# A change to a kernel

A Trainium2 kernel in raw Bass. Each change is traced through the code before it is run; then its result is given, and at the end why.

## The inputs

From the reference program:

~~~python
D_MODEL = 1024
BATCH = 1
SEQ = 128
DEPTH = 1
DEC_BATCH = 1
DEC_SEQ = 512
PAST_LEN = 128
GRID_W = 64
N_HEADS = 6
HEAD_DIM = 64
V_DIM = 2 * HEAD_DIM
ATTN_QK_WIDTH = N_HEADS * 2 * HEAD_DIM
ATTN_V_WIDTH = N_HEADS * V_DIM
N_FOURIER_GROUPS = 4
FOURIER_GROUP_DIM = 64
FOURIER_WIDTH = N_FOURIER_GROUPS * FOURIER_GROUP_DIM
IN_WIDTH = 2 * ATTN_QK_WIDTH + ATTN_V_WIDTH + FOURIER_WIDTH + 2 * D_MODEL
N_EXPERTS = 16
CAPACITY_FACTOR = 2
D_FF = 2816
ROPE_THETA = 10000.0
Q_BLOCK = 128
EPS = 1e-6
SUBLN_EPS = 1e-5
N_MOD = 6
kernel_name = 'hybrid_diffusion_diffattn_fnet_ec'
_drawn_inputs = setup_inputs
def setup_inputs(seed: int = 0) -> dict:
    key = jax.random.key(seed)
    ks = jax.random.split(key, 32)
    f32 = jnp.float32
    nrm = lambda k, shape, s: jax.random.normal(k, shape, f32) * s
    return {
        'x_prompt': nrm(ks[0], (BATCH, SEQ, D_MODEL), 1.0),
        'x_sample': nrm(ks[1], (DEC_BATCH, DEC_SEQ, D_MODEL), 1.0),
        'c': nrm(ks[2], (DEC_BATCH, D_MODEL), 1.0),
        'cache_k': nrm(ks[3], (DEC_BATCH, DEPTH, N_HEADS, PAST_LEN, 2 * HEAD_DIM), 1.0),
        'cache_v': nrm(ks[4], (DEC_BATCH, DEPTH, N_HEADS, PAST_LEN, V_DIM), 1.0),
        'c_ctx': nrm(ks[5], (D_MODEL,), 1.0),
        'w_mod': nrm(ks[6], (DEPTH, D_MODEL, N_MOD * D_MODEL), 0.5 * D_MODEL ** -0.5),
        'b_mod': nrm(ks[7], (DEPTH, N_MOD * D_MODEL), 0.02),
        'g_pre_mix': 1.0 + nrm(ks[8], (DEPTH, D_MODEL), 0.02),
        'g_post_mix': 1.0 + nrm(ks[9], (DEPTH, D_MODEL), 0.02),
        'g_pre_ffn': 1.0 + nrm(ks[10], (DEPTH, D_MODEL), 0.02),
        'g_post_ffn': 1.0 + nrm(ks[11], (DEPTH, D_MODEL), 0.02),
        'w_in': nrm(ks[12], (DEPTH, D_MODEL, IN_WIDTH), D_MODEL ** -0.5),
        'lam_q1': nrm(ks[13], (DEPTH, HEAD_DIM), 0.1),
        'lam_k1': nrm(ks[14], (DEPTH, HEAD_DIM), 0.1),
        'lam_q2': nrm(ks[15], (DEPTH, HEAD_DIM), 0.1),
        'lam_k2': nrm(ks[16], (DEPTH, HEAD_DIM), 0.1),
        'g_subln': 1.0 + nrm(ks[17], (DEPTH, V_DIM), 0.02),
        'w_proj_attn': nrm(ks[18], (DEPTH, ATTN_V_WIDTH, D_MODEL), ATTN_V_WIDTH ** -0.5),
        'w_proj_fourier': nrm(ks[19], (DEPTH, FOURIER_WIDTH, D_MODEL), FOURIER_WIDTH ** -0.5),
        'w_out': nrm(ks[20], (DEPTH, D_MODEL, D_MODEL), D_MODEL ** -0.5),
        'w_router': nrm(ks[21], (DEPTH, D_MODEL, N_EXPERTS), D_MODEL ** -0.5),
        'w_gate': nrm(ks[22], (DEPTH, N_EXPERTS, D_MODEL, D_FF), D_MODEL ** -0.5),
        'w_up': nrm(ks[23], (DEPTH, N_EXPERTS, D_MODEL, D_FF), D_MODEL ** -0.5),
        'w_down': nrm(ks[24], (DEPTH, N_EXPERTS, D_FF, D_MODEL), D_FF ** -0.5),
    }
def setup_inputs(seed=0):
    import zlib
    import numpy as np
    out = dict(_drawn_inputs(seed))
    spreads = {}
    factors = {'g_post_ffn': 8.0, 'lam_k1': 2.902, 'lam_k2': 2.874, 'g_subln': 3.295}
    for name, (base, spread) in spreads.items():
        noise = np.random.default_rng([zlib.crc32(name.encode()), seed]).standard_normal(out[name].shape)
        drawn = base * np.exp(spread * noise) if base else spread * noise
        out[name] = __import__('jax').numpy.asarray(drawn.astype(out[name].dtype))
    for name, factor in factors.items():
        out[name] = (out[name] * factor).astype(out[name].dtype)
    return out
~~~

## The kernel

This version passes the check below. Parts that the changes do not touch are left out, as marked.

~~~python
from contextlib import ExitStack
import math
import numpy as np
import concourse.bass as bass
from concourse import mybir
F32 = mybir.dt.float32
F32R = mybir.dt.float32r
U32 = mybir.dt.uint32
I32 = mybir.dt.int32
ALU = mybir.AluOpType
ACT = mybir.ActivationFunctionType
AXX = mybir.AxisListType.X
P = 128
D = 1024
KD = D // P
# ... lines 16 to 18 left out
NT = TOK // P
NL = LAT // P
# ... lines 21 to 23 left out
HALF = QKV // 2
FW = 256
FD = 64
KEYS = P + LAT + CTX
E_ = 16
# ... lines 29 to 34 stand in the diff
NMOD = 6
GRID_W = 64
LAM_INIT = 0.8 - 0.6 * math.exp(-0.3 * 0)
EPS = 1e-6
SUB_EPS = 1e-5
GUR = 11
DR = 11
WB = 3
NITEM = H * NT
SB0 = 16512
def constants():
    tok = np.arange(LAT)
    half = DH // 4
    fr = 10000.0 ** (-np.arange(half) / half)
    ang = np.stack([np.outer(tok // GRID_W, fr), np.outer(tok % GRID_W, fr)], 1)
    cos = np.repeat(np.cos(ang)[:, :, None, :], 2, 2)
    sin = np.stack([-np.sin(ang), np.sin(ang)], 2)
    rope = np.stack([cos.reshape(LAT, DH), sin.reshape(LAT, DH)], 1)
    def dft(n):
        a = 2 * np.pi * (np.outer(np.arange(n), np.arange(n)) % n) / n
        return np.cos(a), np.sin(a)
    def seq(n):
        c, s = dft(n)
        return np.stack([c, s], 1) / math.sqrt(n * FD)
# ... lines 59 to 67 stand in the diff
            return nc.alloc_sbuf_tensor_at(name, shape, dt, offset=SB0 + off)
        def sem(name):
            return ctx.enter_context(nc.semaphore(name))
# ... lines 71 to 77 stand in the diff
        x1 = at("x1", RING, [P, NT, D])
        E0 = RING + NT * D * 4
        zero = at("zero", 0, [P, D])
# ... lines 81 to 119 left out
        on = [at(f"on{i}", M0 + 12800 + 512 * i, [P, P]) for i in range(2)]
# ... lines 121 to 125 left out
        nl = at("nl", M0 + 15104, [P, NITEM])
        oss = at("oss", M0 + 15360, [P, NITEM])
        ort = at("ort", M0 + 15616, [P, NITEM])
# ... lines 129 to 140 stand in the diff
        topv = at("topv", E0 + 24576, [E_, CT])
        topi = at("topi", E0 + 24896, [E_, CT], U32)
        topf = at("topf", E0 + 25216, [E_, CT])
        S0 = [E0 + 53248]
        def small(name, shape, dt=F32):
            off = S0[0]
            S0[0] += (int(np.prod(shape[1:])) * 4 + 31) // 32 * 32
            return at(name, off, shape, dt)
        ident = small("ident", [P, P])
        w_r = small("w_r", [P, KD, E_])
# ... lines 151 to 164 left out
        idxT = small("idxT", [CT, E_], I32)
        gT = small("gT", [CT, E_])
        idx_g, idx_s = small("idx_g", [CT, 1], I32), small("idx_s", [CT, 1], I32)
# ... lines 168 to 182 left out
        z_done, z_act, z_dve = sem("z_done"), sem("z_act"), sem("z_dve")
        t_done, t_ev = sem("t_done"), sem("t_ev")
        nk_stored, nv_stored = sem("nk_stored"), sem("nv_stored")
        g_done, g_ev, fm_done, fm_ev = sem("g_done"), sem("g_ev"), sem("fm_done"), sem("fm_ev")
        s_done, negm_ready, p_ready, a_ready = sem("s_done"), sem("negm_ready"), sem("p_ready"), sem("a_ready")
        aT_done, aT_ev, pv_done, o_sq, on_ready, oT_done, oT_ev = (
            sem(n) for n in ("aT_done", "aT_ev", "pv_done", "o_sq", "on_ready", "oT_done", "oT_ev"))
        mg_done, sig_done, mg_ev = sem("mg_done"), sem("sig_done"), sem("mg_ev")
        gg_done, gg_ev = sem("gg_done"), sem("gg_ev")
        y_done, y_sq, y_used, x1_ready, x1_sq, x2_ready, x2_T = (
            sem(n) for n in ("y_done", "y_sq", "y_used", "x1_ready", "x1_sq", "x2_ready", "x2_T"))
        h2_a, h2_v, lg_done, lneg_ready, lexp_ready, aff_ready, affT_done, affT_used = (
            sem(n) for n in ("h2_a", "h2_v", "lg_done", "lneg_ready", "lexp_ready", "aff_ready", "affT_done", "affT_used"))
        x2_stored = [sem(f"x2_stored{i}") for i in range(2)]
        top_ready, topT_done, idx_ready = sem("top_ready"), sem("topT_done"), sem("idx_ready")
        w_hi_ready, w_lo_ready, w_used = sem("w_hi_ready"), sem("w_lo_ready"), sem("w_used")
        x_hi_ready = sem("x_hi_ready")
        hT_hi_ready, hT_lo_ready = sem("hT_hi_ready"), sem("hT_lo_ready")
        mixer_gone, router_gone = sem("mixer_gone"), sem("router_gone")
        gu_ld = [sem(f"gu_ld{i}") for i in range(GUR)]
        d_ld = [sem(f"d_ld{i}") for i in range(DR)]
        idxg_set, idxs_set, gathered, scattered = (
            sem(n) for n in ("idxg_set", "idxs_set", "gathered", "scattered"))
        pool_turn = sem("pool_turn")
        xeT_done, xeT_ev, sil_ready, hid_ready, hidT_done, yr_ready = (
            sem(n) for n in ("xeT_done", "xeT_ev", "sil_ready", "hid_ready", "hidT_done", "yr_ready"))
        ld_fin = [sem(f"ld_fin{t}") for t in range(NT)]
        gg2_done, gg2_ev, f_sq, f_ready, out_stored = (
            sem(n) for n in ("gg2_done", "gg2_ev", "f_sq", "f_ready", "out_stored"))
# ... lines 212 to 218 stand in the diff
               (w_in, 2 * QKV, HALF), (w_in, 2 * QKV + HALF, HALF)]
        SLABS = MOD1 + INP + MOD2
        N_IN, N_MOD2 = len(MOD1), len(MOD1) + len(INP)
        UNITS = [("f", N_IN, c, t) for c in range(2) for t in (0, NL)]
        for n, kind in enumerate("kkqqvv"):
            UNITS += [(kind, N_IN + 1 + n, n % 2, t) for t in range(NT)]
        ev_of, counts = [], {"a": 0, "v": 0}
        for kind, _, _, t in UNITS:
            who = "v" if kind in "qk" and t < NL else "a"
            counts[who] += 1
            ev_of.append((who, counts[who]))
        QK = [u for u, x in enumerate(UNITS) if x[0] in "qk"]
# ... lines 231 to 237 left out
            return 1 if t == NL else 0
        def slab_multiplied(eng, n):
            if N_IN <= n < N_MOD2:
# ... lines 241 to 272 stand in the diff
        @block.sync
        def _(sp):
            sp.dma_start(ident[:, :], a["eye"]).then_inc(ld_eye, 16)
            for t in TILES:
                src = a["x_prompt"][0] if t == NL else a["x_sample"][0, t * P:(t + 1) * P]
                sp.dma_start(x1[:, t, :], src).then_inc(ld_x[t], 16)
            par = [(a["b_mod"], 0, 48), (a["g_pre_mix"], 48, 8), (a["g_post_mix"], 56, 8), (a["g_pre_ffn"], 64, 8),
                   (a["g_post_ffn"], 72, 8), (a["c"], 80, 8)]
            for v, r, n in par:
                sp.dma_start(prow[r:r + n, :], v.rearrange("o (k p) -> (o k) p", p=P)).then_inc(ld_par, 16)
            sp.dma_start(prow[88:96, :], a["c_ctx"].rearrange("(k p) -> k p", p=P)).then_inc(ld_par, 16)
            sp.dma_start(prow[96:97, :], a["g_subln"]).then_inc(ld_par, 16)
# ... lines 285 to 292 left out
            for i, name in enumerate(("lam_q1", "lam_k1", "lam_q2", "lam_k2")):
                sp.dma_start(lamv[:, i, :], a[name].to_broadcast([P, DH])).then_inc(ld_lam, 16)
            sp.dma_start(rope[:, :, :, :], a["rope"].rearrange("(t p) c d -> p t c d", p=P)).then_inc(ld_tab, 16)
            sp.dma_start(w_r[:, :, :], a["w_router"][0].rearrange("(k p) e -> p k e", p=P)).then_inc(ld_wr, 16)
# ... lines 297 to 300 left out
            sp.dma_start(dftl[:, :, :, :], a["dftl"].rearrange("(t p) c n -> p t c n", p=P)).then_inc(ld_dft, 16)
            sp.dma_start(dftc[:, :, :], a["dftc"]).then_inc(ld_dft, 16)
            sp.dma_start(chan[:, :], a["chan"]).then_inc(ld_dft, 16)
            for n in range(3, len(SLABS)):
                load_slab(n)
            sp.wait_ge(fm_done, 4)
            sp.dma_start(w_pa[:, :, :], a["w_proj_attn"][0].rearrange("(h p) n -> p h n", p=P)).then_inc(ld_wp, 16)
            sp.dma_start(w_pf[:, :, :], a["w_proj_fourier"][0].rearrange("(h p) n -> p h n", p=P)).then_inc(ld_wp, 16)
            for j in range(4):
                if j == 0:
                    slab_multiplied(sp, len(SLABS) - 1)
                if j == 1:
                    sp.wait_ge(pv_done, NITEM)
                for g in range(2):
                    c0 = 3 * QKV + FW + g * D + j * 256
                    sp.dma_start(gate_w[j][:, g, :, :],
# ... lines 317 to 343 stand in the diff
            for t in range(NT):
                sp.wait_ge(f_ready, t + 1)
                dst = y_prompt[0] if t == NL else y_sample[0, t * P:(t + 1) * P]
                sp.dma_start(dst, fout[:, t, :]).then_inc(out_stored, 16)
            sp.wait_ge(out_stored, 16 * NT)
            sp.wait_ge(nk_stored, 32)
            sp.wait_ge(nv_stored, 16)
        @block.gpsimd
        def _(pool):
            steps = [0]
            def link(ins):
                steps[0] += 1
                ins.then_inc(p_chain, 1)
# ... lines 357 to 368 left out
            for n in range(2):
                u = QK[NT * n + NL]
                wait_unit(pool, u)
                pool.dma_start(new_k[0, 0, 3 * n:3 * n + 3].rearrange("h s d -> s h d"),
                               zr[(NT * n + NL) % 3][:, :].rearrange("p (h d) -> p h d", h=3)).then_inc(nk_stored, 16)
            wait_unit(pool, len(UNITS) - 1)
            pool.dma_start(new_v[0, 0].rearrange("h s d -> s h d"),
                           vr[:, 5, :].rearrange("p (h d) -> p h d", h=H)).then_inc(nv_stored, 16)
# ... lines 377 to 389 left out
            pool.sem_inc(router_gone, 1)
            def gather():
                pool.indirect_dma_start(xe[:, :], None, xn_dram[:, :],
                                        bass.IndirectOffsetOnAxis(ap=idx_g[:, :], axis=0)).then_inc(gathered, 16)
            def scatter():
                pool.indirect_dma_start(ysum_dram[:, :], bass.IndirectOffsetOnAxis(ap=idx_s[:, :], axis=0),
                                        yr[:, :], None, compute_op=ALU.add).then_inc(scattered, 16)
# ... lines 397 to 407 stand in the diff
                pool.sem_inc(pool_turn, 1)
                pool.tensor_copy(idx_s[:, :], idxT[:, bass.ds(e, 1)]).then_inc(idxs_set, 1)
                pool.wait_ge(idxs_set, e + 1)
                pool.sem_inc(pool_turn, 1)
# ... lines 412 to 422 stand in the diff
                rstd(rsx[:, t:t + 1], ssx[:, t:t + 1], D, EPS).then_inc(f_rs, 1)
        @block.tensor
        def _(pe):
            def mm(out, lhsT, rhs, first, last, **kw):
                return pe.matmul(out, lhsT, rhs, start=first, stop=last, **kw)
            pe.wait_ge(ld_eye, 16)
            pe.wait_ge(ld_par, 16 * 8)
            pe.transpose(ps[:, 7, 384:384 + 97], prow[:, :], ident[0:97, 0:97]).then_inc(par_T, 1)
            def x_lat(k):
                for t in range(NL):
                    last = pe.transpose(ps[:, k % 4, t * P:(t + 1) * P], xn[:, t, k * P:(k + 1) * P], ident[:, :])
# ... lines 434 to 457 left out
            def transposes(j):
# ... lines 459 to 461 left out
                if j < len(QK):
                    wait_unit(pe, QK[j])
                    src = zr[j % 3][:, :]
                else:
                    pe.wait_ge(ld_cache, 32)
                    src = ck_rows[:, (j - len(QK)) * HALF:(j - len(QK) + 1) * HALF]
# ... lines 468 to 530 left out
            def trans_a(i):
# ... lines 532 to 536 left out
                for j in range(n):
                    dst = ps[:, 4, j * P:(j + 1) * P] if j < 4 else ps[:, 5, 0:P]
# ... lines 539 to 622 left out
            def aff_T(i):
# ... lines 624 to 627 left out
                dst = ps[0:E_, 7, 0:P] if t == NL else ps[0:E_, 7, t * P:(t + 1) * P]
                pe.transpose(dst, aff[i % 2][:, :], ident[:, :]).then_inc(affT_done, 1)
# ... lines 630 to 637 left out
                    aff_T(i - 3)
            pe.wait_ge(top_ready, 1)
            pe.transpose(ps[0:CT, 5, 0:E_], topf[:, :], ident[0:E_, 0:E_])
# ... lines 641 to 695 stand in the diff
                    last = pe.transpose(ps[:, 2 * c + k // 4, (k % 4) * P:(k % 4 + 1) * P],
                                        GG2[:, c, k:k + 1].to_broadcast([P, P]), ident[:, :])
            last.then_inc(gg2_done, 1)
        @block.scalar
        def _(act):
# ... lines 701 to 704 left out
            act.activation(sil_c[:, :, :], pT[:, C_COL:C_COL + 16].rearrange("p (c k) -> p c k", c=2),
                           ACT.Silu).then_inc(silu_ready, 1)
# ... lines 707 to 714 left out
            for k in range(1, KD, 2):
                act.wait_ge(xT_lat, k + 1)
                act.activation(hT[:, k, 0:LAT], ps[:, k % 4, :], ACT.Identity, bias=modT[:, SH1 + k, 0:1],
                               scale=A1[:, 0, k:k + 1]).then_inc(h_odd, 1)
            def t_copy(j):
# ... lines 720 to 725 left out
                kind, _, half, t = UNITS[QK[j]]
# ... lines 727 to 781 left out
            def o_copy(i):
                h, t = items[i]
                act.wait_ge(oT_done, i + 1)
                act.activation(oT[:, h, t * P:(t + 1) * P], ps[:, 7, 0:P], ACT.Copy,
                               scale=gsub[:, 0:1]).then_inc(oT_ev, 1)
# ... lines 787 to 795 left out
            for m in range(KD):
                for g in range(2):
                    buf = (sg_a, sg_f)[g]
# ... lines 799 to 827 left out
            def l_exp(i):
# ... lines 829 to 831 left out
                act.activation(aff[i % 2][:, :], ps[:, 6, 0:E_], ACT.Exp, bias=lneg[:, i:i + 1],
                               accum_out=lden[:, i:i + 1]).then_inc(lexp_ready, 1)
            for i in range(NT + 2):
# ... lines 835 to 837 left out
                if 1 <= i < NT + 1:
                    h2_high(i - 1)
                if i >= 2:
# ... lines 841 to 877 stand in the diff
                               ACT.Copy).then_inc(gg2_ev, 1)
            for t in range(NT):
                act.wait_ge(ld_fin[t], 16)
                act.activation(fout[:, t, :], fin[:, t, :], ACT.Square, accum_out=ssx[:, t:t + 1]).then_inc(f_sq, 1)
        @block.vector
        def _(dve):
            steps = [0]
            def link(ins):
                steps[0] += 1
                ins.then_inc(v_chain, 1)
                dve.wait_ge(v_chain, steps[0])
            dve.wait_ge(par_T, 1)
            dve.tensor_copy(pT[:, :], ps[:, 7, 384:384 + 97]).then_inc(par_ready, 1)
            for t in TILES:
                dve.wait_ge(x_rs, TILES.index(t) + 1)
                dve.tensor_scalar(xn[:, t, :], x1[:, t, :], rsx[:, t:t + 1], None, ALU.mult).then_inc(xn_ready, 1)
# ... lines 894 to 896 left out
            for i in range(2):
                dve.tensor_tensor_reduce(zt[:, DH * i:DH * (i + 1)], lamv[:, 2 * i, :], lamv[:, 2 * i + 1, :], 1.0, 0.0,
                                         ALU.mult, ALU.add, lsum[:, i:i + 1]).then_inc(lam_sum, 1)
            dve.wait_ge(lam_exp, 1)
            dve.tensor_scalar(nlam[:, :], lexp[:, 1:2], lexp[:, 0:1], LAM_INIT, ALU.subtract, ALU.subtract)
            def gain(out, col, gcol, plus):
                for c in range(2):
                    last = dve.scalar_tensor_tensor(out[:, c, :], modT[:, col:col + KD, c], plus,
# ... lines 905 to 924 left out
            for j, u in enumerate(QK):
                kind, n, half, t = UNITS[u]
# ... lines 927 to 943 left out
                for x in range(2):
                    last = dve.tensor_tensor(t5[:, :, :, x, :], b5[:, :, :, 1 - x, :],
# ... lines 946 to 991 left out
            for m in range(KD):
                for g, (buf, out) in enumerate(((sg_a, t_pa), (sg_f, sg_f))):
# ... lines 994 to 998 left out
                    last = dve.tensor_tensor(out[:, LAT:TOK], buf[:, LAT:TOK], ps[:, 4 * g + 3, 0:P], ALU.mult)
# ... lines 1000 to 1039 left out
            for i in range(NT + 3):
                if i < NT:
                    residual(i)
                if i == 3:
                    dve.wait_ge(affT_done, 1)
                    dve.tensor_copy(work_c[:, :], ps[0:E_, 7, 0:P]).then_inc(affT_used, 1)
# ... lines 1046 to 1053 left out
            link(dve.tensor_copy(work[:, :], ps[0:E_, 7, :]))
            choose(work, LAT, 0, CL)
            dve.tensor_copy(topf[:, 0:CL], topi[:, 0:CL])
            dve.tensor_scalar(topf[:, CL:CT], topi[:, CL:CT], float(LAT), None, ALU.add).then_inc(top_ready, 1)
            dve.wait_ge(topT_done, 1)
# ... lines 1059 to 1104 stand in the diff
                link(dve.scalar_tensor_tensor(fout[:, t, :], fin[:, t, :], rsx[:, t:t + 1], ggrow2[:, cond(t), :],
                                              ALU.mult, ALU.mult))
                dve.tensor_tensor(fout[:, t, :], fout[:, t, :], x1[:, t, :], ALU.add).then_inc(f_ready, 1)
_INS = ["x_prompt", "x_sample", "c", "cache_k", "cache_v", "c_ctx", "w_mod", "b_mod", "g_pre_mix", "g_post_mix",
        "g_pre_ffn", "g_post_ffn", "w_in", "lam_q1", "lam_k1", "lam_q2", "lam_k2", "g_subln", "w_proj_attn",
        "w_proj_fourier", "w_out", "w_router", "w_gate", "w_up", "w_down"]
_OUTS = [(1, CTX, D), (1, LAT, D), (1, 1, H, CTX, 2 * DH), (1, 1, H, CTX, 2 * DH)]
def kernel(**inputs):
    import concourse.bacc as _bacc
# ... lines 1114 to 1120 stand in the diff
        aps[name] = nc.dram_tensor(f"in_{name}", v.shape, F32, kind="ExternalInput").ap()
    outs = [nc.dram_tensor(f"out_{i}", s, F32, kind="ExternalOutput").ap() for i, s in enumerate(_OUTS)]
    program(nc, aps, outs)
    r = _run(nc, [arrays], core_ids=[0])
    return tuple(r.results[0][f"out_{i}"] for i in range(len(_OUTS)))
~~~

## The check

Each version is built for the chip and then run in the instruction-level simulator with its race detector on. The run must end, and the outputs must be finite and agree with the reference within bounds. A version can fail by a data race, a semaphore race, a deadlock, NaN or inf, wrong values, a read of memory that it has not written, or a refusal by the build. The simulator fills memory that was never written with NaN and refuses most reads of bytes that still belong to an earlier tile.

## Change 1, to the kernel above

~~~diff
--- before.py
+++ after.py
@@ -29,6 +29,7 @@
 FF = 2816
 NF = FF // P
 NS = NF // 2
+NCH = 2 * NS
 CL = 2 * LAT // E_
 CC = 2 * CTX // E_
 CT = CL + CC
@@ -59,9 +60,13 @@
     c, s = dft(FD)
     chan = np.concatenate([np.kron(np.eye(2), c), np.kron(np.eye(2), -s)], 1)
     return {"rope": rope, "dftl": seq(LAT), "dftc": seq(CTX), "chan": chan, "eye": np.eye(P)}
+def gate_up_blocks(w_gate, w_up):
+    both = np.stack([np.asarray(w_gate)[0], np.asarray(w_up)[0]])
+    both = both.reshape(2, E_, 2, KD // 2, P, NS, 256).transpose(1, 5, 2, 4, 3, 0, 6)
+    return np.ascontiguousarray(both).reshape(E_, NCH, P, 2048)
 def program(nc, a, o):
     w_mod, w_in, w_out = a["w_mod"][0], a["w_in"][0], a["w_out"][0]
-    w_gate, w_up, w_down = a["w_gate"][0], a["w_up"][0], a["w_down"][0]
+    w_gu, w_down = a["w_gu"], a["w_down"][0]
     y_prompt, y_sample, new_k, new_v = o
     with ExitStack() as ctx:
         def at(name, off, shape, dt=F32):
@@ -71,7 +76,7 @@
         ps = ctx.enter_context(nc.psum_tensor("ps", [P, 8, 512], F32))
         xn_dram = nc.dram_tensor("xn_dram", [TOK, D], F32)
         ysum_dram = nc.dram_tensor("ysum_dram", [TOK, D], F32)
-        gu_ring = at("gu_ring", 0, [P, GUR, KD, 256])
+        gu_ring = at("gu_ring", 0, [P, GUR, 2, 1024])
         D0 = GUR * 8192
         d_ring = [at(f"d_ring{i}", D0 + i * 4096, [P, D]) for i in range(DR)]
         RING = D0 + DR * 4096
@@ -129,12 +134,12 @@
         xe = at("xe", E0, [CT, D])
         yr = at("yr", E0 + 4096, [CT, D])
         xeT = at("xeT", E0 + 8192, [P, KD, CT])
-        sil = [at(f"sil{i}", E0 + 10752 + 1024 * i, [CT, 256]) for i in range(2)]
-        hid = [at(f"hid{i}", E0 + 12800 + 1024 * i, [CT, 256]) for i in range(2)]
+        sil = at("sil", E0 + 10752, [CT, 256])
+        hid = at("hid", E0 + 11776, [CT, 256])
         x_hi = at("x_hi", E0 + 14848, [P, KD, CT], F32R)
         x_lo = at("x_lo", E0 + 17408, [P, KD, CT], F32R)
-        h_hi = [at(f"h_hi{i}", E0 + 19968 + 640 * i, [P, 2, CT], F32R) for i in range(2)]
-        h_lo = [at(f"h_lo{i}", E0 + 21248 + 640 * i, [P, 2, CT], F32R) for i in range(2)]
+        h_hi = [at(f"h_hi{i}", E0 + 19968 + 640 * i, [P, 2, CT], F32R) for i in range(3)]
+        h_lo = [at(f"h_lo{i}", E0 + 12800 + 640 * i, [P, 2, CT], F32R) for i in range(3)]
         w_hi = at("w_hi", E0 + 22528, [P, WB, 2, 512], F32R)
         w_lo = at("w_lo", E0 + 22528 + WB * 4096, [P, WB, 2, 512], F32R)
         work = at("work", E0 + 22528, [E_, LAT])
@@ -212,7 +217,8 @@
         o_rows = sem("o_rows")
         x_rs, o_rs, y_rs, x1_rs, f_rs = (sem(n) for n in ("x_rs", "o_rs", "y_rs", "x1_rs", "f_rs"))
         p_chain = sem("p_chain")
-        v_chain, v_loop = sem("v_chain"), sem("v_loop")
+        v_chain = sem("v_chain")
+        x_mul, x_add = sem("x_mul"), sem("x_add")
         MOD1 = [(w_mod, 512 * i, 512) for i in range(4)]
         MOD2 = [(w_mod, 512 * i, 512) for i in range(4, 12)]
         INP = [(w_in, 3 * QKV, FW), (w_in, QKV, HALF), (w_in, QKV + HALF, HALF), (w_in, 0, HALF), (w_in, HALF, HALF),
@@ -241,32 +247,43 @@
                 eng.wait_ge(z_done, max(u for u, x in enumerate(UNITS) if x[1] == n) + 1)
             else:
                 eng.wait_ge(mod_done, n + 1 if n < N_IN else n + 1 - len(INP))
-        def pair(s):
-            a_, b_ = (2 * s) % GUR, (2 * s + 1) % GUR
-            return min(a_, b_), max(a_, b_)
-        STEPS = []
-        for s_ in range(NS + 2):
-            STEPS.append(([("gu", s_, q) for q in range(KD // 2)] if s_ < NS else []) +
-                         ([("d", s_ - 2, f) for f in range(2)] if s_ >= 2 else []))
-        WUNITS = [x for y in STEPS for x in y]
-        NW = len(WUNITS)
-        gu_end = [max(n for n, x in enumerate(WUNITS) if x[:2] == ("gu", s_)) + 1 for s_ in range(NS)]
-        d_end = [max(n for n, x in enumerate(WUNITS) if x[:2] == ("d", s_)) + 1 for s_ in range(NS)]
+        def step_units(s):
+            gu = [("gu", s, q) for q in range(KD // 2)]
+            if s == 0:
+                return gu
+            if s == NS - 1:
+                return gu + [("d", s - 2, 0), ("d", s - 2, 1), ("d", s - 1, 0), ("d", s - 1, 1)]
+            return gu + [("d", (s - 2) % NS, 0), ("d", (s - 2) % NS, 1)]
+        BODY = [x for s_ in range(NS) for x in step_units(s_)]
+        NW = len(BODY)
+        place = {x: n for n, x in enumerate(BODY)}
         assert NW % WB == 0
+        EARLY = place["d", NS - 1, 0]
+        def val(e, per, c):
+            return e[0] * per + (e[1] * per + c)
+        def number(e):
+            return e[0] + e[1]
+        def is_first(e):
+            return isinstance(e[0], int) and number(e) == 0
+        def is_past(e):
+            return isinstance(e[0], int) and number(e) == E_
+        def unit_no(e, n):
+            if is_past(e):
+                return E_ * NW - 2 + n - EARLY
+            if is_first(e):
+                return n if n < EARLY else n - 2
+            return val(e, NW, n - 2)
+        def unit_slot(e, n):
+            if is_first(e) or is_past(e):
+                return unit_no(e, n) % WB
+            return (n - 2) % WB
         def unit_src(unit):
             kind, s, q = unit
             if kind == "d":
-                return d_ring[(2 * s + q) % DR][:, :].rearrange("p (a n) -> p a n", a=2)
-            lo, hi = pair(s)
-            return gu_ring[:, lo:hi + 1:hi - lo, 2 * q:2 * q + 2, :]
-        def unit_dst(buf, unit, n):
-            dst = buf[:, n % WB, :, :]
-            if unit[0] == "gu":
-                return dst.rearrange("p k (g n) -> p g k n", g=2)
-            return dst
-        def gate_cols(s):
-            first = (2 * s) % GUR == pair(s)[0]
-            return (slice(0, 256), slice(256, 512)) if first else (slice(256, 512), slice(0, 256))
+                return d_ring[(2 * s + q) % DR][:, :]
+            return gu_ring[:, (2 * s + q // 2) % GUR, q % 2, :]
+        def unit_dst(buf, slot):
+            return buf[:, slot, :, :].rearrange("p a n -> p (a n)")
         def loaded(eng, n):
             eng.wait_ge(ld_slab[n % 3], 16 * (n // 3 + 1))
         block = ctx.enter_context(nc.Block())
@@ -317,27 +334,47 @@
                                  w_in[:, c0:c0 + 256].rearrange("(k p) n -> p k n", p=P)).then_inc(ld_gate[j], 16)
             sp.wait_ge(mg_done, 8)
             sp.dma_start(wo_sb[:, :, :], w_out.rearrange("(k p) n -> p k n", p=P)).then_inc(ld_wo, 16)
-            def load_expert(e, turn):
+            def gu_load(e, j):
+                if j >= GUR:
+                    sp.wait_ge(w_lo_ready, unit_no(e, place["gu", (j - GUR) // 2, 2 * ((j - GUR) % 2) + 1]) + 1)
+                elif is_first(e):
+                    sp.wait_ge(mixer_gone, 1)
+                else:
+                    b = j + GUR
+                    sp.wait_ge(w_lo_ready, unit_no((e[0], e[1] - 1), place["gu", b // 2, 2 * (b % 2) + 1]) + 1)
+                src = w_gu[bass.ds(number(e), 1), j].rearrange("o p n -> p (o n)")
+                sp.dma_start(gu_ring[:, j % GUR, :, :].rearrange("p a n -> p (a n)"), src).then_inc(gu_ld[j % GUR], 16)
+            def d_load(e, j):
+                if j >= DR:
+                    sp.wait_ge(w_lo_ready, unit_no(e, place["d", (j - DR) // 2, (j - DR) % 2]) + 1)
+                elif is_first(e):
+                    sp.wait_ge(router_gone if j >= 5 else mixer_gone, 1)
+                elif j + DR >= 2 * (NS - 1):
+                    sp.wait_ge(w_lo_ready, unit_no(e, place["d", NS - 1, (j + DR) % 2]) + 1)
+                else:
+                    b = j + DR
+                    sp.wait_ge(w_lo_ready, unit_no((e[0], e[1] - 1), place["d", b // 2, b % 2]) + 1)
+                src = w_down[bass.ds(number(e), 1), j * P:(j + 1) * P, :].rearrange("o p n -> p (o n)")
+                sp.dma_start(d_ring[j % DR][:, :], src).then_inc(d_ld[j % DR], 16)
+            def load_expert(e):
                 for s in range(NS):
-                    for kind, j in (("gu", 2 * s), ("gu", 2 * s + 1), ("d", 2 * s), ("d", 2 * s + 1)):
-                        ends = gu_end if kind == "gu" else d_end
-                        if j >= GUR:
-                            n = ends[(j - GUR) // 2]
-                            sp.wait_ge(w_lo_ready, n if turn is None else turn * NW + (NW + n))
-                        elif turn is None:
-                            sp.wait_ge(router_gone if kind == "d" and j >= 5 else mixer_gone, 1)
-                        else:
-                            sp.wait_ge(w_lo_ready, turn * NW + ends[(j + GUR) // 2])
-                        if kind == "gu":
-                            w = (w_gate, w_up)[j % 2]
-                            src = w[bass.ds(e, 1), :, s * 256:(s + 1) * 256].rearrange("o (k p) n -> p (o k) n", p=P)
-                            sp.dma_start(gu_ring[:, j % GUR, :, :], src).then_inc(gu_ld[j % GUR], 16)
-                        else:
-                            src = w_down[bass.ds(e, 1), j * P:(j + 1) * P, :].rearrange("o p n -> p (o n)")
-                            sp.dma_start(d_ring[j % DR][:, :], src).then_inc(d_ld[j % DR], 16)
-            load_expert(0, None)
+                    gu_load(e, 2 * s)
+                    gu_load(e, 2 * s + 1)
+                    if s == 1 and not is_first(e):
+                        d_load((e[0], e[1] - 1), 2 * NS - 2)
+                        d_load((e[0], e[1] - 1), 2 * NS - 1)
+                    if s >= 2:
+                        d_load(e, 2 * s - 4)
+                        d_load(e, 2 * s - 3)
+                d_load(e, 2 * NS - 4)
+                d_load(e, 2 * NS - 3)
+            sp.wait_ge(nk_stored, 32)
+            sp.wait_ge(nv_stored, 16)
+            load_expert((0, 0))
             with sp.Fori(0, E_ - 1) as turn:
-                load_expert(turn + 1, turn)
+                load_expert((turn, 1))
+            d_load((0, E_ - 1), 2 * NS - 2)
+            d_load((0, E_ - 1), 2 * NS - 1)
             sp.wait_ge(scattered, 16 * (NT + E_))
             for t in range(NT):
                 sp.dma_start(fin[:, t, :], ysum_dram[t * P:(t + 1) * P, :]).then_inc(ld_fin[t], 16)
@@ -397,11 +434,15 @@
             pool.tensor_copy(idx_g[:, :], idxT[:, 0:1]).then_inc(idxg_set, 1)
             pool.wait_ge(idxg_set, 1)
             gather()
-            with pool.Fori(0, E_ - 1) as e:
-                pool.wait_ge(xeT_done, e + 1)
+            pool.wait_ge(xeT_done, 1)
+            pool.tensor_copy(idx_g[:, :], idxT[:, 1:2]).then_inc(idxg_set, 1)
+            pool.wait_ge(idxg_set, 2)
+            gather()
+            with pool.Fori(0, E_ - 2) as e:
+                pool.wait_ge(xeT_done, e + 2)
                 pool.sem_inc(pool_turn, 1)
-                pool.tensor_copy(idx_g[:, :], idxT[:, bass.ds(e + 1, 1)]).then_inc(idxg_set, 1)
-                pool.wait_ge(idxg_set, e + 2)
+                pool.tensor_copy(idx_g[:, :], idxT[:, bass.ds(e + 2, 1)]).then_inc(idxg_set, 1)
+                pool.wait_ge(idxg_set, e + 3)
                 pool.sem_inc(pool_turn, 1)
                 gather()
                 pool.wait_ge(scattered, (e + NT) * 16)
@@ -412,11 +453,12 @@
                 pool.wait_ge(yr_ready, e + 2)
                 pool.sem_inc(pool_turn, 1)
                 scatter()
-            pool.wait_ge(scattered, 16 * (E_ - 1 + NT))
-            pool.tensor_copy(idx_s[:, :], idxT[:, E_ - 1:E_]).then_inc(idxs_set, 1)
-            pool.wait_ge(idxs_set, E_)
-            pool.wait_ge(yr_ready, E_ + 1)
-            scatter()
+            for e in (E_ - 2, E_ - 1):
+                pool.wait_ge(scattered, 16 * (e + NT))
+                pool.tensor_copy(idx_s[:, :], idxT[:, e:e + 1]).then_inc(idxs_set, 1)
+                pool.wait_ge(idxs_set, e + 1)
+                pool.wait_ge(yr_ready, e + 2)
+                scatter()
             pool.wait_ge(scattered, 16 * (NT + E_))
             for t in range(NT):
                 pool.wait_ge(f_sq, t + 1)
@@ -641,55 +683,82 @@
             pe.transpose(ps[0:CT, 5, E_:2 * E_], topv[:, :], ident[0:E_, 0:E_]).then_inc(topT_done, 1)
             pe.wait_ge(idx_ready, 1)
             def split_product(e, n, out, lhs, first, last_):
-                pe.wait_ge(w_lo_ready, e * NW + (n + 1))
+                slot = unit_slot(e, n)
+                pe.wait_ge(w_hi_ready, unit_no(e, n) + 1)
                 for a_ in range(2):
                     hi, lo = lhs(a_)
-                    o_ = out(a_)
-                    mm(o_, hi, w_hi[:, n % WB, a_, :], first(a_), False)
-                    mm(o_, lo, w_hi[:, n % WB, a_, :], False, False)
-                    ins = mm(o_, hi, w_lo[:, n % WB, a_, :], False, last_(a_))
+                    mm(out(a_), hi, w_hi[:, slot, a_, :], first(a_), False)
+                    mm(out(a_), lo, w_hi[:, slot, a_, :], False, False)
+                pe.wait_ge(w_lo_ready, unit_no(e, n) + 1)
+                for a_ in range(2):
+                    ins = mm(out(a_), lhs(a_)[0], w_lo[:, slot, a_, :], False, last_(a_))
                 ins.then_inc(w_used, 1)
-            def gate_up(e, s, q, n):
-                if s >= 3 and q == 0:
-                    pe.wait_ge(hid_ready, e * NS + (s - 2))
-                split_product(e, n, lambda a_: ps[0:CT, s % 3, :],
+            def gate_up(e, s, q):
+                if q == 0 and s >= 3:
+                    pe.wait_ge(hid_ready, val(e, NS, s - 2))
+                elif q == 0 and not is_first(e):
+                    pe.wait_ge(hid_ready, val(e, NS, (s + 9 if s < 2 else 8) - NS + 1))
+                split_product(e, place["gu", s, q], lambda a_: ps[0:CT, s % 3, :],
                               lambda a_: (x_hi[:, 2 * q + a_, :], x_lo[:, 2 * q + a_, :]),
                               lambda a_: q == 0 and a_ == 0, lambda a_: q == KD // 2 - 1 and a_ == 1)
             def hid_T(e, s):
-                pe.wait_ge(hid_ready, e * NS + (s + 1))
-                if s >= 1:
-                    pe.wait_ge(hT_lo_ready, e * NS + s)
+                pe.wait_ge(hid_ready, val(e, NS, s + 1))
+                if s >= 1 or not is_first(e):
+                    pe.wait_ge(hT_lo_ready, val(e, NS, s))
                 for f in range(2):
-                    last = pe.transpose(ps[:, 7, f * CT:(f + 1) * CT], hid[s % 2][:, f * P:(f + 1) * P],
-                                        ident[0:CT, 0:CT])
+                    last = pe.transpose(ps[:, 7, f * CT:(f + 1) * CT], hid[:, f * P:(f + 1) * P], ident[0:CT, 0:CT])
                 last.then_inc(hidT_done, 1)
-            def down(e, s, f, n):
-                pe.wait_ge(hT_lo_ready, e * NS + (s + 1))
+            def down(e, s, f, at_):
+                if f == 0:
+                    pe.wait_ge(hT_lo_ready, val(e, NS, s + 1))
                 if s == 0 and f == 0:
-                    pe.wait_ge(yr_ready, e + 1)
-                split_product(e, n, lambda a_: ps[0:CT, 5 + a_, :],
-                              lambda a_: (h_hi[s % 2][:, f, :], h_lo[s % 2][:, f, :]),
+                    pe.wait_ge(yr_ready, val(e, 1, 1))
+                split_product(at_, place["d", s, f], lambda a_: ps[0:CT, 5 + a_, :],
+                              lambda a_: (h_hi[s % 3][:, f, :], h_lo[s % 3][:, f, :]),
                               lambda a_: s == 0 and f == 0, lambda a_: s == NS - 1 and f == 1)
-            pe.sem_inc(w_used, WB)
-            with pe.Fori(0, E_) as e:
-                pe.wait_ge(gathered, (e + 1) * 16)
+            def tokens_T(e):
+                pe.wait_ge(gathered, val(e, 16, 16))
+                if not is_first(e):
+                    pe.wait_ge(x_mul, val(e, 2, 0))
                 for k in range(KD):
                     last = pe.transpose(ps[:, 3 + k // 4, (k % 4) * CT:(k % 4 + 1) * CT], xe[:, k * P:(k + 1) * P],
                                         ident[0:CT, 0:CT])
                 last.then_inc(xeT_done, 1)
-                pe.wait_ge(xeT_ev, e + 1)
-                n = 0
-                for s, units in enumerate(STEPS):
-                    for kind, us, q in units:
-                        if kind == "gu":
-                            gate_up(e, us, q, n)
-                            n += 1
-                    if 1 <= s < NS + 1:
+            def before(e):
+                return (e[0], e[1] - 1)
+            def after(e):
+                return (e[0], e[1] + 1)
+            def multiply_expert(e, more):
+                for s in range(NS):
+                    for q in range(KD // 2):
+                        if s == 0 and q == 0:
+                            pe.wait_ge(xeT_ev, val(e, 1, 1))
+                        gate_up(e, s, q)
+                        if s == NS - 1 and q == 1:
+                            hid_T(e, s - 1)
+                    if s == 0 and not is_first(e):
+                        hid_T(before(e), NS - 1)
+                    if 1 <= s < NS - 1:
                         hid_T(e, s - 1)
-                    for kind, us, q in units:
-                        if kind == "d":
-                            down(e, us, q, n)
-                            n += 1
+                    if s == 3 and more:
+                        tokens_T(after(e))
+                    if s == 1 and not is_first(e):
+                        for f in range(2):
+                            down(before(e), NS - 1, f, e)
+                    if s >= 2:
+                        for f in range(2):
+                            down(e, s - 2, f, e)
+                for f in range(2):
+                    down(e, NS - 2, f, e)
+            pe.sem_inc(w_used, WB)
+            tokens_T((0, 0))
+            multiply_expert((0, 0), True)
+            with pe.Fori(0, E_ - 2) as r:
+                multiply_expert((r, 1), True)
+            multiply_expert((0, E_ - 1), False)
+            hid_T((0, E_ - 1), NS - 1)
+            for f in range(2):
+                down((0, E_ - 1), NS - 1, f, (0, E_))
             pe.wait_ge(yr_ready, E_ + 1)
             for c in range(2):
                 for k in range(KD):
@@ -841,37 +910,77 @@
                     l_exp(i - 2)
             act.wait_ge(idx_ready, 1)
             act.sem_inc(yr_ready, 1)
-            def ring_wait(e, kind, s, q):
-                if kind == "gu" and q == 0:
-                    for j in (2 * s, 2 * s + 1):
-                        act.wait_ge(gu_ld[j % GUR], e * 32 + 16 * (j // GUR + 1))
+            def high(e, unit, of):
+                kind, s, q = unit
+                n = place[unit]
+                if kind == "gu" and q % 2 == 0:
+                    j = 2 * s + q // 2
+                    act.wait_ge(gu_ld[j % GUR], val(of, 32, 16 * (j // GUR + 1)))
                 if kind == "d":
                     j = 2 * s + q
-                    act.wait_ge(d_ld[j % DR], e * 32 + 16 * (j // DR + 1))
-            with act.Fori(0, E_) as e:
-                n = 0
-                for s, units in enumerate(STEPS):
-                    for x in range(max(len(units), 2)):
-                        if x == 2 or len(units) == 2 and x == 0:
-                            if 1 <= s < NS + 1:
-                                act.wait_ge(w_used, e * NW + (gu_end[s - 1] + WB))
-                                act.activation(sil[(s - 1) % 2][:, :], ps[0:CT, (s - 1) % 3, gate_cols(s - 1)[0]],
-                                               ACT.Silu).then_inc(sil_ready, 1)
-                            if s >= 2:
-                                act.wait_ge(hidT_done, e * NS + (s - 1))
-                                if s >= 4:
-                                    act.wait_ge(w_used, e * NW + (d_end[s - 4] + WB))
-                                act.activation(h_hi[s % 2][:, :, :].rearrange("p f c -> p (f c)"), ps[:, 7, 0:2 * CT],
-                                               ACT.Copy).then_inc(hT_hi_ready, 1)
-                        if x < len(units):
-                            ring_wait(e, *units[x])
-                            act.wait_ge(w_used, e * NW + (n + 1))
-                            act.activation(unit_dst(w_hi, units[x], n), unit_src(units[x]), ACT.Copy).then_inc(w_hi_ready, 1)
-                            n += 1
-                act.wait_ge(w_used, e * NW + (NW + WB))
-                act.wait_ge(scattered, (e + NT) * 16)
+                    act.wait_ge(d_ld[j % DR], val(of, 32, 16 * (j // DR + 1)))
+                act.wait_ge(w_used, unit_no(e, n) + 1)
+                act.activation(unit_dst(w_hi, unit_slot(e, n)), unit_src(unit), ACT.Copy).then_inc(w_hi_ready, 1)
+            def silu(e, s):
+                act.wait_ge(w_used, unit_no(e, place["gu", s, KD // 2 - 1]) + (1 + WB))
+                if s >= 1 or not is_first(e):
+                    act.wait_ge(hid_ready, val(e, NS, s))
+                act.activation(sil[:, :], ps[0:CT, s % 3, 0:256], ACT.Silu).then_inc(sil_ready, 1)
+            def h_high(e, s, at_):
+                act.wait_ge(hidT_done, val(e, NS, s + 1))
+                if s >= 3:
+                    act.wait_ge(w_used, unit_no(e, place["d", s - 3, 1]) + (1 + WB))
+                elif not is_first(e):
+                    last = (9, 10, 8)[s]
+                    of = e if last == 10 else (e[0], e[1] - 1)
+                    act.wait_ge(w_used, unit_no(of, place["d", last, 1]) + (1 + WB))
+                act.activation(h_hi[s % 3][:, :, :].rearrange("p f c -> p (f c)"), ps[:, 7, 0:2 * CT],
+                               ACT.Copy).then_inc(hT_hi_ready, 1)
+            def tokens_high(e, n):
+                act.wait_ge(x_add, val(e, 2, 2))
+                if not is_first(e):
+                    act.wait_ge(w_used, n)
+                act.activation(x_hi[:, :, :], xeT[:, :, :], ACT.Copy).then_inc(x_hi_ready, 1)
+            def result_out(e, at_):
+                act.wait_ge(w_used, unit_no(at_, place["d", NS - 1, 1]) + (1 + WB))
+                act.wait_ge(scattered, val(e, 16, 16 * NT))
+                gate = gT[:, bass.ds(number(e), 1)]
                 act.activation(yr[:, :], ps[0:CT, 5:7, :].rearrange("p b n -> p (b n)"), ACT.Copy,
-                               scale=gT[:, bass.ds(e, 1)]).then_inc(yr_ready, 1)
+                               scale=gate).then_inc(yr_ready, 1)
+            def expert_high(e, more):
+                prev = (e[0], e[1] - 1)
+                for s in range(NS):
+                    for x, unit in enumerate(step_units(s)):
+                        if unit[0] == "d" and s == 1:
+                            if is_first(e):
+                                continue
+                            high(e, unit, prev)
+                        else:
+                            high(e, unit, e)
+                        if x == 0 and s == 0 and not is_first(e):
+                            silu(prev, NS - 1)
+                        if x == 0 and s >= 1:
+                            silu(e, s - 1)
+                        if x == 0 and s == 1 and not is_first(e):
+                            h_high(prev, NS - 1, e)
+                        if x == 0 and s >= 2:
+                            h_high(e, s - 2, e)
+                        if x == 2 and s == 2 and not is_first(e):
+                            result_out(prev, e)
+                        if x == 4 and s == NS - 1:
+                            h_high(e, NS - 2, e)
+                        if x == 6 and s == NS - 1 and more:
+                            tokens_high((e[0], e[1] + 1), unit_no(e, place["gu", NS - 1, KD // 2 - 1]) + (1 + WB))
+            tokens_high((0, 0), 0)
+            expert_high((0, 0), True)
+            with act.Fori(0, E_ - 2) as r:
+                expert_high((r, 1), True)
+            expert_high((0, E_ - 1), False)
+            for f in range(2):
+                high((0, E_), ("d", NS - 1, f), (0, E_ - 1))
+            silu((0, E_ - 1), NS - 1)
+            h_high((0, E_ - 1), NS - 1, (0, E_))
+            result_out((0, E_ - 1), (0, E_))
             act.wait_ge(gg2_done, 1)
             for b in range(4):
                 act.activation(ggrow2[:, b // 2, (b % 2) * 512:(b % 2 + 1) * 512], ps[:, b, :],
@@ -1059,46 +1168,72 @@
             dve.tensor_copy(idxT[:, :], ps[0:CT, 5, 0:E_])
             dve.tensor_copy(gT[:, :], ps[0:CT, 5, E_:2 * E_]).then_inc(idx_ready, 1)
             dve.wait_ge(idx_ready, 1)
-            with dve.Fori(0, E_) as e:
-                dve.wait_ge(xeT_done, e + 1)
+            def tokens_scaled(e):
+                dve.wait_ge(xeT_done, val(e, 1, 1))
                 for c, (c0, c1) in enumerate(((0, CL), (CL, CT))):
                     src = ps[:, 3:5, 0:4 * CT].rearrange("p b (k c) -> p b k c", k=4)[:, :, :, c0:c1]
                     dst = xeT[:, :, :].rearrange("p (b k) c -> p b k c", b=2)[:, :, :, c0:c1]
                     gain_ = A2[:, c, :].rearrange("p (b k) -> p b k", b=2).unsqueeze(3).to_broadcast([P, 2, 4, c1 - c0])
-                    dve.tensor_tensor(dst, src, gain_, ALU.mult).then_inc(v_loop, 1)
-                dve.wait_ge(v_loop, e * 2 + 2)
+                    dve.tensor_tensor(dst, src, gain_, ALU.mult).then_inc(x_mul, 1)
+            def tokens_shifted(e):
+                dve.wait_ge(x_mul, val(e, 2, 2))
                 for c, (c0, c1) in enumerate(((0, CL), (CL, CT))):
                     dst = xeT[:, :, c0:c1]
                     shift = modT[:, SH2:SH2 + KD, c:c + 1].to_broadcast([P, KD, c1 - c0])
-                    last = dve.tensor_tensor(dst, dst, shift, ALU.add)
-                last.then_inc(x_hi_ready, 1)
-                dve.wait_ge(x_hi_ready, e * 2 + 1)
-                dve.tensor_copy(x_hi[:, :, :], xeT[:, :, :]).then_inc(x_hi_ready, 1)
-                dve.wait_ge(x_hi_ready, e * 2 + 2)
+                    dve.tensor_tensor(dst, dst, shift, ALU.add).then_inc(x_add, 1)
+            def tokens_low(e):
+                dve.wait_ge(x_hi_ready, val(e, 1, 1))
                 dve.tensor_tensor(x_lo[:, :, :], xeT[:, :, :], x_hi[:, :, :].bitcast(F32), ALU.subtract).then_inc(xeT_ev, 1)
-                n = 0
-                for s, units in enumerate(STEPS):
-                    for x in range(max(len(units), 2)):
-                        if x == 2 or len(units) == 2 and x == 0:
-                            if 1 <= s < NS + 1:
-                                dve.wait_ge(sil_ready, e * NS + s)
-                                if s >= 3:
-                                    dve.wait_ge(hidT_done, e * NS + (s - 2))
-                                dve.tensor_tensor(hid[(s - 1) % 2][:, :], sil[(s - 1) % 2][:, :],
-                                                  ps[0:CT, (s - 1) % 3, gate_cols(s - 1)[1]],
-                                                  ALU.mult).then_inc(hid_ready, 1)
-                            if s >= 2:
-                                dve.wait_ge(hT_hi_ready, e * NS + (s - 1))
-                                dve.tensor_tensor(h_lo[s % 2][:, :, :].rearrange("p f c -> p (f c)"), ps[:, 7, 0:2 * CT],
-                                                  h_hi[s % 2][:, :, :].rearrange("p f c -> p (f c)").bitcast(F32),
-                                                  ALU.subtract).then_inc(hT_lo_ready, 1)
-                        if x < len(units):
-                            kind, us, q = units[x]
-                            dve.wait_ge(w_hi_ready, e * NW + (n + 1))
-                            ins = dve.tensor_tensor(unit_dst(w_lo, units[x], n), unit_src(units[x]),
-                                                    unit_dst(w_hi, units[x], n).bitcast(F32), ALU.subtract)
-                            ins.then_inc(w_lo_ready, 1)
-                            n += 1
+            def low(e, unit):
+                n = place[unit]
+                slot = unit_slot(e, n)
+                dve.wait_ge(w_hi_ready, unit_no(e, n) + 1)
+                dve.tensor_tensor(unit_dst(w_lo, slot), unit_src(unit), unit_dst(w_hi, slot).bitcast(F32),
+                                  ALU.subtract).then_inc(w_lo_ready, 1)
+            def gated(e, s):
+                dve.wait_ge(sil_ready, val(e, NS, s + 1))
+                if s >= 1 or not is_first(e):
+                    dve.wait_ge(hidT_done, val(e, NS, s))
+                dve.tensor_tensor(hid[:, :], sil[:, :], ps[0:CT, s % 3, 256:512], ALU.mult).then_inc(hid_ready, 1)
+            def h_low(e, s):
+                dve.wait_ge(hT_hi_ready, val(e, NS, s + 1))
+                dve.tensor_tensor(h_lo[s % 3][:, :, :].rearrange("p f c -> p (f c)"), ps[:, 7, 0:2 * CT],
+                                  h_hi[s % 3][:, :, :].rearrange("p f c -> p (f c)").bitcast(F32),
+                                  ALU.subtract).then_inc(hT_lo_ready, 1)
+            def expert_low(e, more):
+                prev, nxt = (e[0], e[1] - 1), (e[0], e[1] + 1)
+                for s in range(NS):
+                    for x, unit in enumerate(step_units(s)):
+                        if unit[0] == "d" and s == 1 and is_first(e):
+                            continue
+                        low(e, unit)
+                        if x == 0 and s == 0 and not is_first(e):
+                            gated(prev, NS - 1)
+                        if x == 0 and s >= 1:
+                            gated(e, s - 1)
+                        if x == 0 and s == 1 and not is_first(e):
+                            h_low(prev, NS - 1)
+                        if x == 0 and s >= 2:
+                            h_low(e, s - 2)
+                        if x == 4 and s == NS - 1:
+                            h_low(e, NS - 2)
+                        if x == 2 and s == 4 and more:
+                            tokens_scaled(nxt)
+                        if x == 2 and s == 6 and more:
+                            tokens_shifted(nxt)
+                        if x == 6 and s == NS - 1 and more:
+                            tokens_low(nxt)
+            tokens_scaled((0, 0))
+            tokens_shifted((0, 0))
+            tokens_low((0, 0))
+            expert_low((0, 0), True)
+            with dve.Fori(0, E_ - 2) as r:
+                expert_low((r, 1), True)
+            expert_low((0, E_ - 1), False)
+            for f in range(2):
+                low((0, E_), ("d", NS - 1, f))
+            gated((0, E_ - 1), NS - 1)
+            h_low((0, E_ - 1), NS - 1)
             dve.wait_ge(gg2_ev, 4)
             for t in range(NT):
                 dve.wait_ge(f_rs, t + 1)
@@ -1114,7 +1249,8 @@
     from concourse.bass_utils import run_bass_kernel_spmd as _run
     nc = _bacc.Bacc("TRN2", target_bir_lowering=False, num_devices=1)
     arrays, aps = {}, {}
-    given = {n: np.ascontiguousarray(inputs[n]) for n in _INS}
+    given = {n: np.ascontiguousarray(inputs[n]) for n in _INS if n not in ("w_gate", "w_up")}
+    given["w_gu"] = gate_up_blocks(inputs["w_gate"], inputs["w_up"])
     given.update({n: np.ascontiguousarray(v, dtype=np.float32) for n, v in constants().items()})
     for name, v in given.items():
         arrays[f"in_{name}"] = v
~~~

### Trace

1. Hunks in order.
- `NCH = 22`.
- `gate_up_blocks` packs gate and up on the host into `w_gu`.
- `gu_ring` becomes `[P, GUR, 2, 1024]`.
- `sil` and `hid` go to one buffer each; `h_hi` and `h_lo` go to three, and `h_lo` moves.
- `v_loop` goes; `x_mul` and `x_add` arrive.
- `STEPS` becomes `BODY`, `place`, `unit_no` and `unit_slot`.
- SP loads are reordered.
- Pool gathers run one expert further ahead.
- PE, ACT and DVE loops become first expert, `Fori` over 14, last expert and a tail.
- The input list drops `w_gate` and `w_up`.

2. Host layout. The reshape is (2, E, half, kk, P, NS, 256); the transpose gives E, NS, half, P, kk, g, 256. Chunk `2*s + half` has row position kk*512 + g*256 + n. Unit q reads chunk `2*s + q // 2`, part `q % 2`, so k = 4(q//2) + 2(q%2) + a = 2q + a, which matches `x_hi[:, 2 * q + a_, :]`. Gate is always columns 0:256 and up 256:512, as `silu` and `gated` read them. The DMA source is 128 by 2048 and the ring slot 2*1024, so shapes agree.

3. Space. `sil` ends at 11776 and `hid` at 12800. `h_lo` is 3*640 and ends at 14720, below `x_hi` at 14848. `h_hi` ends at 21888, below 22528. All sit inside bytes that the old four pairs covered. No overlap.

4. Unit numbering. Body sizes are 4, nine times 6, and 8: NW = 66, divisible by 3. `EARLY` is 8, and indices 8 and 9 are the previous expert's d10. Expert 0 skips them: n=7 gives 7, n=10 gives 8, and n=65 gives 63. Expert 1 starts at 66-2 = 64. Expert 15 ends at 1053, and the past form gives 1054 and 1055. Slots: (n-2)%3 agrees with the number mod 3 since 66 is a multiple of 3; 1054%3 = 1 follows 1053%3 = 0. Does `(r, 0)` at r=0 go wrong, since it is not recognised as first? The formula errs only for n<8; its uses name gu s>=5, gu 10 or d units, all with n above 9. It holds.

5. Weight buffers. `w_used` starts at 3, so unit k finished means at least k+4. ACT waits for unit number + 1, which is unit k-3 finished, before rewriting `w_hi`. DVE's `w_lo` write follows `w_hi_ready`, so it inherits that. PE waits for hi, then lo, and increments after the last product. `split_product` starts bank s%3 only at q=0, a=0; for down, banks 5 and 6 each start once, at s=0, f=0. No other group enters those banks meanwhile.

6. Loads. `gu_load` j>=11 waits for the unit pair of chunk j-11. For j<11 of a later expert it is chunk j+11 of the previous one. For d, j=9 and 10 wait for d10 placed in the current body; d20 and d21 of the previous expert are issued at s=1, before them. Each ring slot gets two loads per expert: `val(of, 32, 16*(j//11+1))` fits, including d20 with `of` the previous expert. Can SP block itself? At s=10, gu 21 waits for gu(5,1); by then d up to 15 is loaded, more than step 5 needs. In the next expert gu 11 waits for gu(0,1), with d20 and d21 already issued. No cycle there.

7. Gate banks 0 to 2. At s>=3, `hid_ready` s-2 means `gated(s-3)` done. For s=0,1,2 of a later expert the counts are 11e-1, 11e and 11e-2: gated 9, 10 and 8 of the previous expert, exactly the last users of banks 0, 1 and 2. ACT's silu read precedes `gated` through `sil_ready`, so the two readers never meet.

8. Single `sil` and `hid`. `silu(s)` waits for `hid_ready` s, so the preceding product has read `sil`. `gated(s)` waits for `hidT_done` s, so the preceding transpose has read `hid`. At the boundary `gated(e,0)` needs `hid_T(prev,10)`, which PE issues after gate_up(0), before anything that needs `gated(e,0)`.

9. Three `h` slots. Slot s%3 waits for d(s-3). For a new expert, s=0 waits for previous d9, s=1 for d10 in the current body, s=2 for previous d8: remainders 0, 1 and 2. Bank 7: `hid_T` waits for `hT_lo_ready` of the preceding one, after ACT then DVE have read. `h_low` comes after `h_high`, so the `h_lo` slot is free as well.

10. Boundary order as possible deadlock. ACT body 1, x=0: silu(e,0), then h_high(prev,10), which needs `hid_T(prev,10)` after gate_up(0). DVE follows with gated(e,0) and h_low(prev,10). PE step 1: gate_up(1), hid_T(e,0), then d10. ACT body 2, x=2: result_out waits for d10, whose operands are all ready. PE step 2 reaches down(e,0), which waits for `yr_ready` e+1, just given. At s=10 `hid_T(9)` follows q=1 and needs gated(9) and h_low(8), both at x=0; ACT's h_high(9) is at x=4. This runs.

11. Tokens. `tokens_T(next)` at s=3 waits for the gather and for `x_mul` = 2·next, the prior DVE reads of banks 3 and 4. DVE scales in body 4 and shifts in body 6 after `x_mul`. ACT writes `x_hi` only after `x_add` and `w_used` past gu(10,3); `tokens_low` waits for `x_hi_ready`, so `x_lo` is free too. `xeT` is rewritten only after `xeT_done(next)`, issued behind the current `xeT_ev`, so `tokens_high` and `tokens_low` have read it.

12. Pool. Gathers 0 and 1 precede the loop; iteration e waits for `xeT_done` e+2, then gathers e+2 and later scatters e. So `xe` and `idx_g` have been read. `tokens_T(e+1)` needs gather e+1, issued in iteration e-1 before its scatter; iteration e-2's scatter needs result_out(e-2), given in body e-1. No circle. The tail scatters 14 and 15 with `yr_ready` 16 and 17. `result_out(e)` waits for 16·(NT+e), so `yr` is free.

13. End and operands. Last-expert tail: 1055 needs 1052 (d9), whose `h_low(9)` was issued earlier. PE's `yr_ready` 17 and SP's final `scattered` come after everything. ACT Copy into F32R with fp32 input, and flattened 1024-wide views, are legal on ACT and DVE. SP's earlier `nk_stored` and `nv_stored` waits depend only on Pool stores issued from mixer units. What `mixer_gone` and `router_gone` wait for is in left-out lines.

14. Weighing. No fault was found. The riskiest new access is the next expert's `x_hi` write inside the current body, closed by `act.wait_ge(w_used, n)` with n past gu(10,3). The remaining doubt is the builder's handling of longer loop expressions and left-out aliases. The forecast is a pass.

Verdict before the run: it passes the check (chance of passing: 84 in 100).

### Result

The version passed the check. It also gave the right result on a Trainium2 chip.

## Why change 1 passed

A near version failed with a data race:

~~~text
RaceCondition: Single-core race (core 0)
WRITE(gu_ring_49) without proper synchronization with prior op READ(vr_66) that updates nv_stored to 16, but this WRITE only waited on nv_stored >= 0. Both are SDMA packets (numbered per (queue, engine) ring, over the whole run, in the order their producers registered them): prior is packets on SWDGE queue 0 (qPoolDynamic) engines 0,1,2,3,4,5,6,7,8,9,10,11,12,13,14,15 (#7 on engine 0); current is packets on HWDGE queue of SP (qSPDynamicHW) engines 0,1,2,3,4,5,6,7,8,9,10,11,12,13,14,15 (#63 on engine 0): different DMA queues, and nothing but a waited semaphore orders packets across queues. Reme [cut]
[cut]
~~~

From that version to this one:

~~~diff
--- before.py
+++ after.py
@@ -266,10 +266,14 @@
         def is_first(e):
             return isinstance(e[0], int) and number(e) == 0
+        def is_past(e):
+            return isinstance(e[0], int) and number(e) == E_
         def unit_no(e, n):
+            if is_past(e):
+                return E_ * NW - 2 + n - EARLY
             if is_first(e):
                 return n if n < EARLY else n - 2
             return val(e, NW, n - 2)
         def unit_slot(e, n):
-            if is_first(e):
+            if is_first(e) or is_past(e):
                 return unit_no(e, n) % WB
             return (n - 2) % WB
@@ -365,4 +369,6 @@
                 d_load(e, 2 * NS - 4)
                 d_load(e, 2 * NS - 3)
+            sp.wait_ge(nk_stored, 32)
+            sp.wait_ge(nv_stored, 16)
             load_expert((0, 0))
             with sp.Fori(0, E_ - 1) as turn:
~~~

It could most easily have broken at the first expert's loads. `gu_ring` starts at offset 0, over space the mixer used, and Pool's `new_v` store still reads `vr[:, 5, :]` by DMA. `sp.wait_ge(nk_stored, 32)` and `sp.wait_ge(nv_stored, 16)` before `load_expert((0, 0))` keep it right.

The near version lacked those lines there. The diff's other lines, `is_past` and its uses, mend a separate fault that the message does not report: without them `unit_no((0, E_), 8)` is 1062, and the tail would wait for `w_used` 1063, while `w_used` ends at 1059. Its message names the pair: a write of `gu_ring` on SP's queue against the read of `vr` that raises `nv_stored` to 16, the write having waited only for `nv_stored >= 0`. The rule is the message's, and the DMA page agrees: being issued earlier on another queue does not order a DMA, and a waited completion semaphore does.

In the kernel before the change, `d` 5 waited for `router_gone`, which Pool raises after issuing that store, and it stood before gate/up chunk 6. In the new order chunks 0 to 9 precede `d` 5, so chunks 6 to 9 lost that wait. Likely `vr` lies under one of them; its address, and whether Pool waits for the store before `router_gone`, are in left-out lines.

The rest holds: weight units are numbered without gaps from 0 to 1055, and the buffers reused in the expert loop are guarded by waited counts: `w_used`, `w_lo_ready`, `hid_ready`, `hidT_done`, `hT_lo_ready`, `xeT_done`, `xeT_ev`, `x_mul`, `yr_ready` and `scattered`.

The trace in hindsight. The forecast was right, but the deciding hazard was not traced. Step 13 mentions the two waits only as a possible hang ("depend only on Pool stores issued from mixer units"), not as what protects `vr`; step 14 names the `x_hi` write as the riskiest access instead. Recounted: 66 units per expert, 64 in the first, last number 1055; `h_lo` ends at 14720; `yr_ready` 16 and 17 at the tail.

Step 13 leaves `mixer_gone` and `router_gone` open as left out. The result settles step 14's doubts about loop expressions and left-out aliases for this version, in the simulator and, by the separate chip result, for the right values there.

To carry over. When loads into memory that earlier phases used are reordered, list the DMAs still reading that memory and check that a waited completion semaphore, not a wait that has moved behind the load, precedes each first write.
